# A change to a kernel

A Trainium2 kernel in raw Bass. Each change is traced through the code before it is run; then its result is given, and at the end why.

## The inputs

From the reference program:

~~~python
D_MODEL = 2048
BATCH = 1
SEQ = 256
DEPTH = 2
N_HEADS = 32
HEAD_DIM = 64
SWA_KV_HEADS = 4
SWA_WINDOW = 128
Q_BLOCK = 128
NSA_KV_HEADS = 4
CMP_LEN = 32
CMP_STRIDE = 16
CMP_HIDDEN = 512
SEL_LEN = 64
SEL_TOPK = 16
NSA_WINDOW = 512
D_FF = 5632
CONV_WIDTH = 3
RMS_EPS = 1e-6
MASK_VALUE = -1e30
FORCE_VALUE = 1e30
N_MIXERS = 2
N_SWA_LAYERS = (DEPTH + 1) // 2
N_NSA_LAYERS = DEPTH // 2
SWA_IN = N_HEADS * HEAD_DIM + 2 * SWA_KV_HEADS * HEAD_DIM
NSA_IN = N_HEADS * HEAD_DIM + 6 * NSA_KV_HEADS * HEAD_DIM + 3 * N_HEADS
F32 = jnp.float32
kernel_name = 'hybrid_swa_sink_nsa_convffn'
_drawn_inputs = setup_inputs
def setup_inputs(seed: int = 0) -> dict:
    key = jax.random.key(seed)
    ks = iter(jax.random.split(key, 32))
    def rnd(shape, scale):
        return jax.random.normal(next(ks), shape, jnp.float32) * scale
    HD = N_HEADS * HEAD_DIM
    return {
        'x': rnd((BATCH, SEQ, D_MODEL), 1.0),
        'norm_g': 1.0 + rnd((DEPTH, 4, D_MODEL), 0.02),
        'swa_w_in': rnd((N_SWA_LAYERS, D_MODEL, SWA_IN), D_MODEL ** -0.5),
        'swa_b_in': rnd((N_SWA_LAYERS, SWA_IN), 0.02),
        'swa_sinks': rnd((N_SWA_LAYERS, N_HEADS), 0.5),
        'swa_w_o': rnd((N_SWA_LAYERS, HD, D_MODEL), HD ** -0.5),
        'swa_b_o': rnd((N_SWA_LAYERS, D_MODEL), 0.02),
        'nsa_w_in': rnd((N_NSA_LAYERS, D_MODEL, NSA_IN), D_MODEL ** -0.5),
        'nsa_cmp_pe': rnd((N_NSA_LAYERS, 2, CMP_LEN, HEAD_DIM), 0.1),
        'nsa_cmp_w1': rnd((N_NSA_LAYERS, 2, CMP_LEN * HEAD_DIM, CMP_HIDDEN), (CMP_LEN * HEAD_DIM) ** -0.5),
        'nsa_cmp_b1': rnd((N_NSA_LAYERS, 2, CMP_HIDDEN), 0.02),
        'nsa_cmp_w2': rnd((N_NSA_LAYERS, 2, CMP_HIDDEN, HEAD_DIM), CMP_HIDDEN ** -0.5),
        'nsa_cmp_b2': rnd((N_NSA_LAYERS, 2, HEAD_DIM), 0.02),
        'nsa_w_o': rnd((N_NSA_LAYERS, HD, D_MODEL), HD ** -0.5),
        'ffn_w_gate': rnd((DEPTH, D_MODEL, D_FF), D_MODEL ** -0.5),
        'ffn_w_up': rnd((DEPTH, D_MODEL, D_FF), D_MODEL ** -0.5),
        'ffn_conv_w': rnd((DEPTH, CONV_WIDTH, D_FF), CONV_WIDTH ** -0.5),
        'ffn_conv_b': rnd((DEPTH, D_FF), 0.02),
        'ffn_w_down': rnd((DEPTH, D_FF, D_MODEL), D_FF ** -0.5),
    }
def setup_inputs(seed=0):
    import zlib
    import numpy as np
    out = dict(_drawn_inputs(seed))
    spreads = {}
    factors = {'nsa_cmp_b1': 6.862, 'nsa_cmp_b2': 4.131, 'ffn_conv_b': 3.557}
    for name, (base, spread) in spreads.items():
        noise = np.random.default_rng([zlib.crc32(name.encode()), seed]).standard_normal(out[name].shape)
        drawn = base * np.exp(spread * noise) if base else spread * noise
        out[name] = jnp.asarray(drawn.astype(out[name].dtype))
    for name, factor in factors.items():
        out[name] = (out[name] * factor).astype(out[name].dtype)
    return out
~~~

## The kernel

This version passes the check below. Parts that the changes do not touch are left out, as marked.

~~~python
from contextlib import ExitStack
import numpy as np
import concourse.bass as bass
from concourse import mybir
F32 = mybir.dt.float32
F32R = mybir.dt.float32r
ALU = mybir.AluOpType
ACT = mybir.ActivationFunctionType
P = 128
S = 256
D = 2048
F = 5632
HD = 64
NH = 32
GROUPS = 4
HPG = NH // GROUPS
KT = D // P
FT = F // P
UNIT = 512
UT = UNIT // P
NF = F // UNIT
CK = 2
CW = CK * UNIT
RING = 4
CH = KT // CK
CHF = FT // CK
FC = CK * P
WINDOW = 128
CMP_LEN, CMP_STRIDE = 32, 16
NC = (S - CMP_LEN) // CMP_STRIDE + 1
EPS = 1e-6
FAR = 1e30
NO_KEY = 1e20
CAUSAL = S // 2 * 3
TT = S // P
NP = 16
KV0, Q0, O0, FF0, DN0 = 0, 1, 5, 9, 31
KC1, KS1, KW1, WK1, WV1, Q1, O1, FF1, DN1 = 35, 36, 37, 38, 39, 40, 44, 48, 70
UNITS = 74
LAG = 2
FIRST_SLOT = 3
LAST_SLOT = 47
PAIR_ORDER = [(0, c) for c in range(6)] + [(1, c) for c in range(6)] + [(0, 6), (0, 7), (1, 6), (1, 7)]
IDLE_PRODUCTS = 11
OUT_PARTS = [(0, 2), (2, 4), (4, 6), (6, 7), (7, 8)]
def first_chunk(u):
    longer = min(max(u - DN0, 0), 4) + min(max(u - DN1, 0), 4)
    return CH * u + (CHF - CH) * longer
CHUNKS = first_chunk(UNITS)
def end_of(u):
    return first_chunk(u) + 14 if u in (O0, O1) else first_chunk(u + 1)
# ... lines 52 to 55 left out
def attention_items(layer):
    if layer == 0:
        return [(i, "swa") for i in range(HPG)]
    return [(0, "cmp")] + [(2 * p + h, k) for p in range(HPG // 2) for k in ("sel", "win") for h in range(2)]
# ... lines 60 to 66 left out
    final = 2 * (per + LAG + 1) - 1
    at = [[[] for _ in range(slots)] for _ in range(GROUPS - 1)] + [[[] for _ in range(LAST_SLOT + 1)]]
# ... lines 69 to 77 left out
def build_program(nc, x, gains, stream, b_in, b_o, sinks, conv, pe, b1, w2, b2k, b2v, w_gates, out):
    with ExitStack() as ctx:
        def sb(name, shape, dt=F32, c=ctx):
            return c.enter_context(nc.sbuf_tensor(name, [P] + shape if isinstance(shape, list) else shape, dt))
        def sem(name):
            return ctx.enter_context(nc.semaphore(name))
        sets = [ctx.enter_context(nc.psum_tensor(f"set{i}", [P, UT, 512], F32)) for i in range(2)]
# ... lines 85 to 87 left out
        norm_banks = [sets[0], sets[1], sets[0], sets[1], sets[1]]
        raw = sb("raw", [RING, CW])
        whi = sb("whi", [RING, CW], F32R)
        wlo = sb("wlo", [RING, CW], F32R)
        x_sb = sb("x_sb", [CH, TT, FC])
# ... lines 93 to 98 left out
        g_sb = sb("g_sb", [8, KT])
# ... lines 100 to 104 left out
        sq_x = sb("sq_x", [TT, 4])
        sq_y = sb("sq_y", [TT, 4])
        sq_total = sb("sq_total", [TT])
        root = sb("root", [TT])
        r_token = sb("r_token", [TT])
        sinks_sb = sb("sinks_sb", [NH])
        neg_sinks = sb("neg_sinks", [NH])
# ... lines 112 to 118 left out
            hs = sb("hs", [KT, 2 * S], F32R, c)
# ... lines 120 to 166 left out
            bias = sb("bias", [HPG, CAUSAL], F32, c)
# ... lines 168 to 190 left out
        rows = nc.dram_tensor("rows", [5, D], F32, kind="Internal").ap()
        raw_in = [sem(f"raw_in{i}") for i in range(RING)]
        hi_ready, lo_ready, chunk_used = sem("hi_ready"), sem("lo_ready"), sem("chunk_used")
        half_ready, evacuated = sem("half_ready"), sem("evacuated")
# ... lines 195 to 201 left out
        x_half, x_half_turned, h_hi_half, h_half = sem("x_half"), sem("x_half_turned"), sem("h_hi_half"), sem("h_half")
        x_ready, x_turned, h_hi_ready, h_ready = sem("x_ready"), sem("x_turned"), sem("h_hi_ready"), sem("h_ready")
        x_squared, y_squared, total_sq = sem("x_squared"), sem("y_squared"), sem("total_sq")
        root_ready, r_ready, diag_ready = sem("root_ready"), sem("r_ready"), sem("diag_ready")
        r_spread, rnorm_ready = sem("r_spread"), sem("rnorm_ready")
        y_first, y_scaled = sem("y_first"), sem("y_scaled")
        k_dup_ready, v_turned, v_ready = sem("k_dup_ready"), sem("v_turned"), sem("v_ready")
        bias_ready = sem("bias_ready")
        scores_ready, scores_read, exp_ready = sem("scores_ready"), sem("scores_read"), sem("exp_ready")
        total_ready, recip_ready, probs_ready = sem("total_ready"), sem("recip_ready"), sem("probs_ready")
# ... lines 212 to 228 left out
        N_CONST = 9
        def items_before(layer, g=0):
            return (0 if layer == 0 else GROUPS * HPG) + g * len(attention_items(layer))
        def bias_before(layer):
            return 0 if layer == 0 else HPG + 3 * HPG
        def turn_bank(c, kt):
            return 2 if c == 0 and kt == 1 else c % 2
        def h_before(n):
            return 0 if n == 0 else CH * (n + 1)
        def group_pair(layer, m):
            return divmod(m, len(attention_pairs(layer)))
# ... lines 240 to 246 left out
        def items_through(layer, m):
            return item(layer, m, -1) + 1
# ... lines 249 to 258 left out
        PAIRS = [GROUPS * len(attention_pairs(layer)) for layer in range(2)]
        def set_of(u):
            if u in (KV0, KC1, KW1, WV1):
                return 1
            if Q0 <= u <= O0 or Q1 <= u <= O1 or u in (KS1, WK1):
                return 0
            base = next(b for b in (DN1, FF1, O1, DN0, FF0, O0) if u >= b)
            return (u - base) % 2
        def before_in_set(u):
            for v in range(u - 1, -1, -1):
                if set_of(v) == set_of(u):
                    return v
            return None
# ... lines 272 to 431 left out
        @block.tensor
        def _(pe):
            mm = nc.tensor.matmul
            def chunk(c, last_c, g, slot, u, rhs, width, kt0, at, tile_before=None, spread=0):
                w = width
                for j in range(CK):
                    first, final = c == 0 and j == 0, c == last_c and j == CK - 1
                    r = rhs(kt0 + j)
                    def high(t):
                        cols = slice(j * UNIT + t * P, j * UNIT + (t + 1) * P)
                        return mm(sets[set_of(u)][:, t, 0:2 * w], whi[:, slot, cols], r, start=first, stop=final)
                    def low(t):
                        cols = slice(j * UNIT + t * P, j * UNIT + (t + 1) * P)
                        return mm(sets[set_of(u)][:, t, w:2 * w], wlo[:, slot, cols], r[:, 0:w], start=False, stop=False)
                    for t in range(UT + 1):
                        if t < UT:
                            if tile_before and t % CK == 0:
                                tile_before(c * UT + j * CK + t // CK)
                            if c == 0 and j == 0 and at is not None:
                                pe.wait_ge(evacuated, at + t)
                            if c == 0 and j == 0 and t == UT - 1 and spread:
                                pe.wait_ge(rnorm_ready, spread + 1)
                            if j == 0 and t == 0:
                                pe.wait_ge(lo_ready, g + 1)
                        if final:
                            if t < UT:
                                low(t)
                            if t > 0:
                                last = high(t - 1)
                        else:
                            if t < UT:
                                high(t)
                            if t > 0:
                                last = low(t - 1)
                last.then_inc(chunk_used, 1)
            def unit(u, source, lp=None, width=S, waits=None, tile_before=None, after_chunk=None, spread=0):
                n = CH
                v = before_in_set(u)
                more_g, more_e = (lp[0] * lp[1], lp[0] * lp[2]) if lp else (0, 0)
                at = None if v is None else more_e + (UT * v + 1)
                for c in range(n):
                    g0 = first_chunk(u) + c
                    if waits:
                        waits(c)
                    chunk(c, n - 1, more_g + g0, g0 % RING, u, lambda kt: source[:, kt, :], width, CK * c, at,
                          tile_before, spread)
                    if after_chunk:
                        after_chunk(c)
            def token_chunk(u, k, source, c, g, tile_before=None):
                n = CHF if source is hid else CH
                for j in range(CK):
                    kt = CK * c + j
                    cols = slice(j * UNIT, (j + 1) * UNIT)
                    first, final = c == 0 and j == 0, c == n - 1 and j == CK - 1
                    turns = [(t, i) for t in range(TT) for i in range(3)] if final else \
                        [(t, i) for i in range(3) for t in range(TT)]
                    for m, (t, i) in enumerate(turns):
                        if tile_before and m % 3 == 0:
                            tile_before(j * CK + m // 3)
                        if first and i == 0:
                            pe.wait_ge(evacuated, UT * (u - 1))
                        if j == 0 and m == 0:
                            pe.wait_ge(lo_ready, g + 1)
                        part = slice(S * (i == 2) + t * P, S * (i == 2) + (t + 1) * P)
                        w = wlo if i == 1 else whi
                        ins = mm(sets[0][:, CK * (k % 2) + t, :], source[:, kt, part], w[:, g % RING, cols],
                                 start=first and i == 0, stop=final and i == 2)
                        if final and t == 0 and i == 2:
                            ins.then_inc(y_first, 1)
                ins.then_inc(chunk_used, 1)
            def token_unit(u, k, source, waits=None):
                for c in range(CHF if source is hid else CH):
                    if waits:
                        waits(c)
                    token_chunk(u, k, source, c, first_chunk(u) + c)
            def output_pair(u, waits, before):
                for n, (k, c) in enumerate(PAIR_ORDER):
                    waits(c)
                    token_chunk(u + k, k, os_, c, first_chunk(u) + n,
                                (lambda tile, n=n: before(n * UT + tile)) if n * UT <= LAST_SLOT else None)
            def turn_x(n, c):
                if n == 0:
                    pe.wait_ge(x_in[c], 16)
                    if c >= 2:
                        pe.wait_ge(x_copied, c - 1)
                elif n < 4 and c == 0:
                    pe.wait_ge(x_half, n)
                else:
                    pe.wait_ge(x_ready, CH * n + c + 1)
                if n == 4 and c >= UT:
                    pe.wait_ge(out_ready, c - UT + 1)
                for kt in range(CK):
                    for t in range(TT):
                        if kt == 1 and t == 0 and c == 0 and 1 <= n < 4:
                            ins.then_inc(x_half_turned, 1)
                            pe.wait_ge(x_ready, CH * n + 1)
                        if n == 0:
                            o = norm_banks[n][:, c % 2, t * S + kt * P:t * S + (kt + 1) * P]
                            src = xT[:, c * CK + kt, t * P:(t + 1) * P]
                        else:
                            o = norm_banks[n][:, c % UT if n == 4 else turn_bank(c, kt), kt * S + t * P:kt * S + (t + 1) * P]
                            src = x_sb[:, c, t, kt * P:(kt + 1) * P]
                        ins = nc.tensor.transpose(o, src, ident[:])
                ins.then_inc(x_turned, 1)
            def h_waits(n):
                def waits(c):
                    if n > 0 and c == 0:
                        pe.wait_ge(h_half, n)
                        return
                    if c + 1 < CH:
                        turn_x(n, c + 1)
                    if n == 0 and c == 6:
                        spread_r(0)
                    pe.wait_ge(h_ready, h_before(n) + c + 1)
                return waits
            def mid_chunk(n):
                def before(tile):
                    if tile == CK:
                        turn_x(n, 1)
                        pe.wait_ge(h_ready, h_before(n) + 1)
                return before
            def keep_busy():
                for _ in range(IDLE_PRODUCTS):
                    mm(sets[1][:, UT - 1, 0:P], ones[:], ident[:], start=True, stop=True)
            def spread_r(n):
                if n == 0:
                    pe.wait_ge(post_in, 32)
                    nc.tensor.transpose(norm_banks[0][0:5 * KT, UT - 1, S:S + P], post_sb[:].rearrange("p a b -> p (a b)"),
                                        ident[:])
                pe.wait_ge(diag_ready, n + 1)
                mm(norm_banks[n][:, UT - 1, 0:S], ones[:], diag[:].rearrange("p a b -> p (a b)"), start=True,
                   stop=True).then_inc(r_spread, 1)
# ... lines 564 to 754 left out
            for layer in range(2):
                q0, o0, ff, dn = ((Q0, O0, FF0, DN0), (Q1, O1, FF1, DN1))[layer]
                n = 2 * layer
                if layer == 0:
                    pe.wait_ge(filled, 5)
                    turn_x(n, 0)
                    unit(KV0, hs, waits=h_waits(n))
                else:
                    turn_x(n, 0)
                    unit(KC1, hs, waits=h_waits(n), tile_before=mid_chunk(n))
                    spread_r(n)
                    unit(KS1, hs, spread=n)
                    unit(KW1, hs)
                    compress_unit(WK1, 0, after_wk)
                    compress_unit(WV1, 1, after_wv)
                q_unit(q0, waits=scaled_waits if layer == 0 else None, after_chunk=after_q0(layer))
                if layer == 1:
                    pe.wait_ge(kc_ready, 1)
# ... lines 773 to 779 left out
                output_pair(o0, o_waits, attention(layer, GROUPS - 1))
                for k in range(2, 4):
                    token_unit(o0 + k, k, os_)
                keep_busy()
                n = 2 * layer + 1
                turn_x(n, 0)
                unit(ff, hs, waits=h_waits(n), tile_before=mid_chunk(n))
                spread_r(n)
                unit(ff + 1, hs, spread=n)
                with pe.Fori(0, NF - 1) as f:
# ... lines 790 to 795 left out
                        pe.wait_ge(hid_ready, NF * layer + NF - 2)
                for k in range(4):
                    token_unit(dn + k, k, hid, hid_waits if k == 0 else None)
                if layer == 0:
                    keep_busy()
            for c in range(CH):
                turn_x(4, c)
        @block.scalar
        def _(act):
            A = nc.scalar.activation
            def split(g0, more=0, turn=0):
                slot = g0 % RING
                act.wait_ge(raw_in[slot], turn + 16 * (g0 // RING + 1))
                if g0 >= RING:
                    act.wait_ge(chunk_used, more + (g0 - RING + 1))
                A(whi[:, slot, :], raw[:, slot, :], ACT.Copy).then_inc(hi_ready, 1)
            def loop_terms(lp):
                return (lp[0] * lp[1], lp[0] * (lp[1] // RING * 16), lp[0] * lp[2]) if lp else (0, 0, 0)
# ... lines 814 to 827 left out
            def unit(u, evac, lp=None, done=RING, after_split=None, norm_next=False):
                more, turn, _ = loop_terms(lp)
                n = CHF if (DN0 <= u < DN0 + 4 or u >= DN1) else CH
                g0 = first_chunk(u)
                last = u == UNITS - 1
                for c in range(done, n + (0 if last else RING - 1)):
                    split(g0 + c, more, turn)
                    if after_split:
                        after_split(c)
                evac()
                if not norm_next:
                    split(g0 + n + RING - 1, more, turn)
            def load_sqrt():
                A(spare[:], eps[:], ACT.Sqrt)
            def take_root(k):
                act.wait_ge(total_sq, k + 1)
                A(root[:], sq_total[:], ACT.Sqrt, bias=eps[:], scale=1.0 / D).then_inc(root_ready, 1)
            def square_x(n, q):
                if n > 0:
                    act.wait_ge(x_ready, CH * n + CK * (q + 1))
                else:
                    act.wait_ge(x_copied, CK * (q + 1))
                for t in range(TT):
                    if q > 0:
                        act.wait_ge(x_squared, 8 * n + 2 * (q - 1) + t + 1)
                    elif n > 0:
                        act.wait_ge(y_squared, 8 * n - 1 + t)
                    A(unread[:, t, :].rearrange("p (a f) -> p a f", a=CK), x_sb[:, q * CK:(q + 1) * CK, t, :], ACT.Square,
                      accum_out=sq_x[:, t, q:q + 1]).then_inc(x_squared, 1)
            def high_of_h(n, gain, c):
                if c == 0:
                    act.wait_ge(x_half_turned, n)
                else:
                    act.wait_ge(x_turned, CH * n + c + 1)
                for kt in range(CK):
                    if c == 0 and kt == 1:
                        ins.then_inc(h_hi_half, 1)
                        act.wait_ge(x_turned, CH * n + 1)
                    ins = A(hs[:, c * CK + kt, 0:S], norm_banks[n][:, turn_bank(c, kt), kt * S:(kt + 1) * S], ACT.Copy,
                            scale=g_sb[:, gain, c * CK + kt:c * CK + kt + 1])
                ins.then_inc(h_hi_ready, 1)
            def high_of_x(c):
                act.wait_ge(x_in[c], 16)
                for kt in range(CK):
                    k = c * CK + kt
                    ins = A(hs[:, k, 0:S], xT[:, k, :], ACT.Copy, scale=g_sb[:, 0, k:k + 1])
                ins.then_inc(h_hi_ready, 1)
# ... lines 875 to 908 left out
            def prenorm(n, gain, u):
                g0 = first_chunk(u)
                for c in range(CH):
                    high_of_h(n, gain, c)
                    if 1 <= c <= 5:
                        split(g0 + c + RING - 2)
                    if 2 <= c <= 5:
                        square_x(n, c - 2)
                    if c == 6:
                        take_root(2 * n)
            def y_evac(u, n, k):
                biased = O0 <= u < O0 + 4
                def evac():
                    for t in range(TT):
                        act.wait_ge(y_first if t == 0 else chunk_used, 4 * n + k + 1 if t == 0 else end_of(u))
                        src = sets[0][:, CK * (k % 2) + t, :]
                        if biased:
                            act.wait_ge(evacuated, UT * u + CK * (t + 1))
                            src = y[:, CK * k:CK * (k + 1), t, :]
                        if k > 0:
                            act.wait_ge(y_squared, 8 * n + 2 * (k - 1) + t + 1)
                        else:
                            act.wait_ge(x_squared, 8 * n + 7 + t)
                        dst = unread[:, t, :].rearrange("p (a f) -> p a f", a=CK) if biased else unread[:, t, :]
                        A(dst, src, ACT.Square, accum_out=sq_y[:, t, k:k + 1]).then_inc(y_squared, 1)
                return evac
            def attention(layer, host):
                at = attention_steps(layer)[host]
                def copy_turned(m, h):
                    act.wait_ge(probs_turned, item(layer, m, h) + 1)
                    if pair_item(layer, m)[1] == "cmp":
                        if m > 0:
                            act.wait_ge(o_ready, items_through(layer, m - 2))
                        A(turned_c[:], ps_turned[:, 0:S], ACT.Copy).then_inc(turned_copied, 1)
                        return
                    if m >= 2:
                        act.wait_ge(o_ready, items_through(layer, m - 2))
                    A(turned[:, m % 2, h, :], ps_turned[:, 0:CAUSAL], ACT.Copy).then_inc(turned_copied, 1)
                def exponents(m, h):
                    g, n = group_pair(layer, m)
                    i, kind = attention_items(layer)[attention_pairs(layer)[n][h]]
                    if kind == "cmp":
                        act.wait_ge(cmp_step, g * 6 + 3)
                        A(probs_c[:], probs_c[:], ACT.Exp, scale=-1.0).then_inc(exp_ready, 1)
                        return
                    act.wait_ge(scores_read, item(layer, m, h) + 1)
                    b = m % 2
                    ends = (0, P, CAUSAL)
                    for t in range(TT):
                        cols = slice(ends[t], ends[t + 1])
                        ins = A(probs[:, m % LAG, h, cols], scored[:, b, h, cols], ACT.Exp, bias=neg_max[:, b, h, t:t + 1],
                                scale=-1.0, accum_out=sums[:, b, h, t:t + 1])
                    if kind == "swa":
                        ins = A(sink_e[:, b, h, :], neg_max[:, b, h, :], ACT.Exp,
                                bias=sinks_sb[:, g * HPG + i:g * HPG + i + 1])
                    ins.then_inc(exp_ready, 1)
                def pair_high(m):
                    g = group_pair(layer, m)[0]
                    p = pair_item(layer, m)[0] // 2
                    act.wait_ge(o_ready, items_through(layer, m))
                    A(os_[:, g * 4 + p, 0:S], ps_o[:, 0:S], ACT.Copy).then_inc(o_hi_ready, 1)
                def step(tile):
                    for m, h in at[tile]:
                        o = m - LAG - 1
                        if h == 1 and o >= 0 and pair_item(layer, o)[1] in ("swa", "win"):
                            pair_high(o)
                        if LAG <= m < PAIRS[layer] + LAG and h < len(pair_heads(layer, m - LAG)):
                            copy_turned(m - LAG, h)
                        if m < PAIRS[layer] and h < len(pair_heads(layer, m)):
                            exponents(m, h)
                return step
# ... lines 980 to 987 left out
            def output_pair(u, evacs, step):
                g0 = first_chunk(u)
                for tile in range(len(PAIR_ORDER) * UT):
                    if tile <= LAST_SLOT:
                        step(tile)
                    if tile >= UT and tile % UT == 0:
                        split(g0 + RING + tile // UT - 1)
                        if tile // UT == 14:
                            evacs[0]()
                evacs[1]()
                split(g0 + 2 * CH + RING - 1)
            for layer in range(2):
# ... lines 1000 to 1079 left out
                load_sqrt()
                for k in range(2, 4):
                    unit(o0 + k, y_evac(o0 + k, n, k), norm_next=k == 3)
                take_root(2 * n + 1)
                prenorm(2 * layer + 1, 4 * layer + 2, ff)
                def ffn_pair(ff, lp, f, first=False):
                    more, turn, _ = loop_terms(lp)
                    unit(ff, lambda: unit_first_half(ff, lp), lp, done=CH if first else RING)
# ... lines 1088 to 1103 left out
                load_sqrt()
                for k in range(4):
                    unit(dn + k, y_evac(dn + k, n + 1, k), norm_next=k == 3)
                take_root(2 * n + 3)
            for c in range(CH):
                act.wait_ge(x_turned, CH * 4 + c + 1)
                A(out_f[:, c * CK:(c + 1) * CK, :].rearrange("p a s -> p (a s)"), norm_banks[4][:, c % UT, :],
                  ACT.Copy).then_inc(out_ready, 1)
        @block.vector
        def _(dve):
            V = nc.vector
            def split(g0, more=0):
                slot = g0 % RING
                dve.wait_ge(hi_ready, more + (g0 + 1))
                V.tensor_tensor(wlo[:, slot, :], raw[:, slot, :], whi[:, slot, :].bitcast(F32),
                                ALU.subtract).then_inc(lo_ready, 1)
            def loop_terms(lp):
                return (lp[0] * lp[1], lp[0] * lp[2]) if lp else (0, 0)
            def unit(u, evac, lp=None, done=RING, after_split=None, norm_next=False):
                more, _ = loop_terms(lp)
                n = CHF if (DN0 <= u < DN0 + 4 or u >= DN1) else CH
                g0 = first_chunk(u)
                last = u == UNITS - 1
                for c in range(done, n + (0 if last else RING - 1)):
                    split(g0 + c, more)
                    if after_split:
                        after_split(c)
                evac()
                if not norm_next:
                    split(g0 + n + RING - 1, more)
# ... lines 1134 to 1144 left out
            def token_sum(squares, squared, value):
                dve.wait_ge(squared, value)
                V.tensor_reduce(sq_total[:], squares[:], mybir.AxisListType.X, ALU.add).then_inc(total_sq, 1)
            def token_inverse(k):
                dve.wait_ge(root_ready, k + 1)
                V.reciprocal(r_token[:], root[:]).then_inc(r_ready, 1)
                dve.wait_ge(r_ready, k + 1)
            def token_r(squares, squared, value, k):
                token_sum(squares, squared, value)
                token_inverse(k)
            def low_of_h(n, gain, c):
                dve.wait_ge(*((h_hi_half, n) if c == 0 else (h_hi_ready, h_before(n) + c + 1)))
                for kt in range(CK):
                    if c == 0 and kt == 1:
                        ins.then_inc(h_half, 1)
                        dve.wait_ge(h_hi_ready, h_before(n) + 1)
                    k = c * CK + kt
                    ins = V.scalar_tensor_tensor(hs[:, k, S:2 * S], norm_banks[n][:, turn_bank(c, kt), kt * S:(kt + 1) * S],
                                                 g_sb[:, gain, k:k + 1], hs[:, k, 0:S].bitcast(F32),
                                                 ALU.mult, ALU.subtract)
                ins.then_inc(h_ready, 1)
            def make_diag():
                for t in range(TT):
                    ins = V.tensor_scalar(diag[:, t, :], ident[:], r_token[:, t:t + 1], None, ALU.mult)
                ins.then_inc(diag_ready, 1)
# ... lines 1170 to 1232 left out
            def scale_y(u, n, k, t):
                cols = slice(k * UNIT, (k + 1) * UNIT)
                gain = gain_rows[:, cols].rearrange("p (a f) -> p a f", a=CK)
                part = y[:, CK * k:CK * (k + 1), t, :]
                dve.wait_ge(y_squared, 8 * n + 2 * k + t + 1)
                if O0 <= u < O0 + 4:
                    V.tensor_tensor(part, part, gain, ALU.mult).then_inc(y_scaled, 1)
                    return
                V.tensor_tensor(part, sets[0][:, CK * (k % 2) + t, :].rearrange("p (a f) -> p a f", a=CK), gain,
                                ALU.mult).then_inc(evacuated, CK)
            def y_evac(u, n, k):
                def evac():
                    if k == 0:
                        dve.wait_ge(rows_in, 16 * (n + 1))
                        if u == O0:
                            dve.wait_ge(bo_in, 16)
                    if O0 <= u < O0 + 4:
                        bias_row = bo_rows[:, k * UNIT:(k + 1) * UNIT].rearrange("p (a f) -> p a f", a=CK)
                        for t in range(TT):
                            dve.wait_ge(y_first if t == 0 else chunk_used, 4 * n + k + 1 if t == 0 else end_of(u))
                            V.tensor_tensor(y[:, CK * k:CK * (k + 1), t, :],
                                            sets[0][:, CK * (k % 2) + t, :].rearrange("p (a f) -> p a f", a=CK), bias_row,
                                            ALU.add).then_inc(evacuated, CK)
                    for t in range(TT if k < 3 else 1):
                        scale_y(u, n, k, t)
                return evac
            def add_y(lo, hi, done, by, f=slice(0, FC)):
                for t in range(TT):
                    ins = V.scalar_tensor_tensor(x_sb[:, lo:hi, t, f], y[:, lo:hi, t, f], r_token[:, t:t + 1],
                                                 x_sb[:, lo:hi, t, f], ALU.mult, ALU.add)
                ins.then_inc(done, by)
            def norms(n, u_last, gain, u=None):
                if n == 0:
                    dve.wait_ge(y_scaled, 7)
                else:
                    dve.wait_ge(evacuated, UT * u_last + CK)
                token_r(sq_y, y_squared, 8 * (n + 1), 2 * n + 1)
                def last_y():
                    scale_y(u_last, n, 3, 1)
                    if n == 0:
                        dve.wait_ge(y_scaled, 8)
                    else:
                        dve.wait_ge(evacuated, UT * (u_last + 1))
                if u is None:
                    for c in range(CH):
                        add_y(c, c + 1, x_ready, 1)
                        if c == 3:
                            last_y()
                    return
                g0 = first_chunk(u)
                add_y(0, 1, x_half, 1, slice(0, P))
                add_y(0, 1, x_ready, 1, slice(P, FC))
                last_y()
                low_of_h(n + 1, gain, 0)
# ... lines 1287 to 1299 left out
                split(g0 + 7)
                token_sum(sq_x, x_squared, 8 * (n + 2))
                low_of_h(n + 1, gain, 6)
                token_inverse(2 * n + 2)
                make_diag()
                low_of_h(n + 1, gain, 7)
            def spread_to_rnorm(n):
                dve.wait_ge(r_spread, n + 1)
                if n == 0:
                    V.tensor_copy(post_rows[0:5 * KT, :], norm_banks[0][0:5 * KT, UT - 1, S:S + P]).then_inc(rows_turned, 1)
                V.tensor_copy(rnorm[:], norm_banks[n][:, UT - 1, 0:S]).then_inc(rnorm_ready, 1)
                dve.wait_ge(rnorm_ready, n + 1)
            def times_r(u, t, k):
# ... lines 1313 to 1403 left out
            def output_pair(u, evacs, step):
                g0 = first_chunk(u)
                for tile in range(len(PAIR_ORDER) * UT):
                    if tile <= LAST_SLOT:
                        step(tile)
                    if tile >= UT and tile % UT == 2:
                        split(g0 + RING + tile // UT - 1)
                        if tile // UT == 14:
                            evacs[0]()
                evacs[1]()
                split(g0 + 2 * CH + RING - 1)
# ... lines 1415 to 1455 left out
                        def evac():
                            if n == 0:
                                dve.wait_ge(gate_half, 1)
                                V.tensor_tensor(gate_t[0:96, :], gate_t[0:96, :], sets[set_of(u)][0:96, 1, S:2 * S],
                                                ALU.add).then_inc(gate_summed, 1)
                                dve.wait_ge(gate_summed, 1)
                                V.tensor_tensor(gate_t[0:96, :], gate_t[0:96, :], rnorm[0:96, :],
                                                ALU.mult).then_inc(gate_scaled, 1)
                                dve.wait_ge(gate_scaled, 1)
                            dve.wait_ge(cmp_h_ready, n + 1)
                            dve.sem_inc(evacuated, UT)
# ... lines 1467 to 1505 left out
                    def evac():
                        if first:
                            spread_to_rnorm(2 * layer + 1)
                            V.memset(gate_in[:, :, 0:2], 0.0).then_inc(cleared, 1)
                            dve.wait_ge(cleared, 1 + layer)
                        add_halves(ff, lambda t: gate_in[:, t, 2:], lp)
# ... lines 1512 to 1548 left out
def kernel(**a):
# ... lines 1550 to 1560 left out
    for layer in range(2):
# ... lines 1562 to 1588 left out
    for name, v in arrays.items():
        arrays[name] = v = np.ascontiguousarray(v)
        args[name] = nc.dram_tensor(f"in_{name}", v.shape, mybir.dt.from_np(v.dtype), kind="ExternalInput").ap()
    out = nc.dram_tensor("out_y", [P, KT, S], F32, kind="ExternalOutput").ap()
# ... lines 1593 to 1597 left out
~~~

## The check

Each version is built for the chip and then run in the instruction-level simulator with its race detector on. The run must end, and the outputs must be finite and agree with the reference within bounds. A version can fail by a data race, a semaphore race, a deadlock, NaN or inf, wrong values, a read of memory that it has not written, or a refusal by the build. The simulator fills memory that was never written with NaN and refuses most reads of bytes that still belong to an earlier tile.

## Change 1, to the kernel above

~~~diff
--- before.py
+++ after.py
@@ -41,7 +41,7 @@
 FIRST_SLOT = 3
 LAST_SLOT = 47
 PAIR_ORDER = [(0, c) for c in range(6)] + [(1, c) for c in range(6)] + [(0, 6), (0, 7), (1, 6), (1, 7)]
-IDLE_PRODUCTS = 11
+IDLE_PRODUCTS = (4, 3)
 OUT_PARTS = [(0, 2), (2, 4), (4, 6), (6, 7), (7, 8)]
 def first_chunk(u):
     longer = min(max(u - DN0, 0), 4) + min(max(u - DN1, 0), 4)
@@ -105,6 +105,7 @@
         sq_x = sb("sq_x", [TT, 4])
         sq_y = sb("sq_y", [TT, 4])
         sq_total = sb("sq_total", [TT])
+        y_part = sb("y_part", [TT])
         root = sb("root", [TT])
         r_token = sb("r_token", [TT])
         sinks_sb = sb("sinks_sb", [NH])
@@ -205,6 +206,7 @@
         root_ready, r_ready, diag_ready = sem("root_ready"), sem("r_ready"), sem("diag_ready")
         r_spread, rnorm_ready = sem("r_spread"), sem("rnorm_ready")
         y_first, y_scaled = sem("y_first"), sem("y_scaled")
+        y_part_sum, y_part_ready, y_root, y_inverse = sem("y_part_sum"), sem("y_part_ready"), sem("y_root"), sem("y_inverse")
         k_dup_ready, v_turned, v_ready = sem("k_dup_ready"), sem("v_turned"), sem("v_ready")
         bias_ready = sem("bias_ready")
         scores_ready, scores_read, exp_ready = sem("scores_ready"), sem("scores_read"), sem("exp_ready")
@@ -231,8 +233,10 @@
             return (0 if layer == 0 else GROUPS * HPG) + g * len(attention_items(layer))
         def bias_before(layer):
             return 0 if layer == 0 else HPG + 3 * HPG
-        def turn_bank(c, kt):
-            return 2 if c == 0 and kt == 1 else c % 2
+        def turn_bank(c, kt, t):
+            return 2 if c == 0 and kt == 1 else t if c == 0 else c % 2
+        def turned_half(n):
+            return [norm_banks[n][:, t, t * P:(t + 1) * P] for t in range(TT)]
         def h_before(n):
             return 0 if n == 0 else CH * (n + 1)
         def group_pair(layer, m):
@@ -432,7 +436,7 @@
         @block.tensor
         def _(pe):
             mm = nc.tensor.matmul
-            def chunk(c, last_c, g, slot, u, rhs, width, kt0, at, tile_before=None, spread=0):
+            def chunk(c, last_c, g, slot, u, rhs, width, kt0, at, tile_before=None, spread=0, low_ready=0):
                 w = width
                 for j in range(CK):
                     first, final = c == 0 and j == 0, c == last_c and j == CK - 1
@@ -443,6 +447,18 @@
                     def low(t):
                         cols = slice(j * UNIT + t * P, j * UNIT + (t + 1) * P)
                         return mm(sets[set_of(u)][:, t, w:2 * w], wlo[:, slot, cols], r[:, 0:w], start=False, stop=False)
+                    if first and low_ready:
+                        pe.wait_ge(lo_ready, g + 1)
+                        for t in range(UT):
+                            if at is not None:
+                                pe.wait_ge(evacuated, at + t)
+                            mm(sets[set_of(u)][:, t, 0:w], whi[:, slot, t * P:(t + 1) * P], r[:, 0:w], start=True, stop=False)
+                            low(t)
+                        pe.wait_ge(h_half, low_ready)
+                        for t in range(UT):
+                            mm(sets[set_of(u)][:, t, w:2 * w], whi[:, slot, t * P:(t + 1) * P], r[:, w:2 * w], start=False,
+                               stop=False)
+                        continue
                     for t in range(UT + 1):
                         if t < UT:
                             if tile_before and t % CK == 0:
@@ -464,7 +480,7 @@
                             if t > 0:
                                 last = low(t - 1)
                 last.then_inc(chunk_used, 1)
-            def unit(u, source, lp=None, width=S, waits=None, tile_before=None, after_chunk=None, spread=0):
+            def unit(u, source, lp=None, width=S, waits=None, tile_before=None, after_chunk=None, spread=0, low_ready=0):
                 n = CH
                 v = before_in_set(u)
                 more_g, more_e = (lp[0] * lp[1], lp[0] * lp[2]) if lp else (0, 0)
@@ -474,30 +490,31 @@
                     if waits:
                         waits(c)
                     chunk(c, n - 1, more_g + g0, g0 % RING, u, lambda kt: source[:, kt, :], width, CK * c, at,
-                          tile_before, spread)
+                          tile_before, spread, low_ready)
                     if after_chunk:
                         after_chunk(c)
             def token_chunk(u, k, source, c, g, tile_before=None):
                 n = CHF if source is hid else CH
-                for j in range(CK):
+                if c == n - 1:
+                    turns = [(j, t, i) for t in range(TT) for j in range(CK) for i in range(3)]
+                else:
+                    turns = [(j, t, i) for j in range(CK) for i in range(3) for t in range(TT)]
+                for m, (j, t, i) in enumerate(turns):
                     kt = CK * c + j
                     cols = slice(j * UNIT, (j + 1) * UNIT)
-                    first, final = c == 0 and j == 0, c == n - 1 and j == CK - 1
-                    turns = [(t, i) for t in range(TT) for i in range(3)] if final else \
-                        [(t, i) for i in range(3) for t in range(TT)]
-                    for m, (t, i) in enumerate(turns):
-                        if tile_before and m % 3 == 0:
-                            tile_before(j * CK + m // 3)
-                        if first and i == 0:
-                            pe.wait_ge(evacuated, UT * (u - 1))
-                        if j == 0 and m == 0:
-                            pe.wait_ge(lo_ready, g + 1)
-                        part = slice(S * (i == 2) + t * P, S * (i == 2) + (t + 1) * P)
-                        w = wlo if i == 1 else whi
-                        ins = mm(sets[0][:, CK * (k % 2) + t, :], source[:, kt, part], w[:, g % RING, cols],
-                                 start=first and i == 0, stop=final and i == 2)
-                        if final and t == 0 and i == 2:
-                            ins.then_inc(y_first, 1)
+                    if tile_before and m % 3 == 0:
+                        tile_before(m // 3)
+                    if kt == 0 and i == 0:
+                        pe.wait_ge(evacuated, UT * (u - 1))
+                    if m == 0:
+                        pe.wait_ge(lo_ready, g + 1)
+                    part = slice(S * (i == 2) + t * P, S * (i == 2) + (t + 1) * P)
+                    w = wlo if i == 1 else whi
+                    final = kt == CK * n - 1 and i == 2
+                    ins = mm(sets[0][:, CK * (k % 2) + t, :], source[:, kt, part], w[:, g % RING, cols],
+                             start=kt == 0 and i == 0, stop=final)
+                    if final and t == 0:
+                        ins.then_inc(y_first, 1)
                 ins.then_inc(chunk_used, 1)
             def token_unit(u, k, source, waits=None):
                 for c in range(CHF if source is hid else CH):
@@ -515,28 +532,34 @@
                     if c >= 2:
                         pe.wait_ge(x_copied, c - 1)
                 elif n < 4 and c == 0:
-                    pe.wait_ge(x_half, n)
+                    keep_busy(0)
+                    pe.wait_ge(x_half, TT * (n - 1) + 1)
                 else:
                     pe.wait_ge(x_ready, CH * n + c + 1)
                 if n == 4 and c >= UT:
                     pe.wait_ge(out_ready, c - UT + 1)
                 for kt in range(CK):
                     for t in range(TT):
-                        if kt == 1 and t == 0 and c == 0 and 1 <= n < 4:
-                            ins.then_inc(x_half_turned, 1)
-                            pe.wait_ge(x_ready, CH * n + 1)
+                        if c == 0 and 1 <= n < 4:
+                            if kt == 0 and t == 1:
+                                ins.then_inc(x_half_turned, 1)
+                                keep_busy(1)
+                                pe.wait_ge(x_half, TT * n)
+                            if kt == 1 and t == 0:
+                                ins.then_inc(x_half_turned, 1)
+                                pe.wait_ge(x_ready, CH * n + 1)
                         if n == 0:
                             o = norm_banks[n][:, c % 2, t * S + kt * P:t * S + (kt + 1) * P]
                             src = xT[:, c * CK + kt, t * P:(t + 1) * P]
                         else:
-                            o = norm_banks[n][:, c % UT if n == 4 else turn_bank(c, kt), kt * S + t * P:kt * S + (t + 1) * P]
+                            o = norm_banks[n][:, c % UT if n == 4 else turn_bank(c, kt, t), kt * S + t * P:kt * S + (t + 1) * P]
                             src = x_sb[:, c, t, kt * P:(kt + 1) * P]
                         ins = nc.tensor.transpose(o, src, ident[:])
                 ins.then_inc(x_turned, 1)
             def h_waits(n):
                 def waits(c):
                     if n > 0 and c == 0:
-                        pe.wait_ge(h_half, n)
+                        pe.wait_ge(h_hi_half, n)
                         return
                     if c + 1 < CH:
                         turn_x(n, c + 1)
@@ -550,8 +573,8 @@
                         turn_x(n, 1)
                         pe.wait_ge(h_ready, h_before(n) + 1)
                 return before
-            def keep_busy():
-                for _ in range(IDLE_PRODUCTS):
+            def keep_busy(k):
+                for _ in range(IDLE_PRODUCTS[k]):
                     mm(sets[1][:, UT - 1, 0:P], ones[:], ident[:], start=True, stop=True)
             def spread_r(n):
                 if n == 0:
@@ -761,7 +784,7 @@
                     unit(KV0, hs, waits=h_waits(n))
                 else:
                     turn_x(n, 0)
-                    unit(KC1, hs, waits=h_waits(n), tile_before=mid_chunk(n))
+                    unit(KC1, hs, waits=h_waits(n), tile_before=mid_chunk(n), low_ready=n)
                     spread_r(n)
                     unit(KS1, hs, spread=n)
                     unit(KW1, hs)
@@ -780,10 +803,9 @@
                 output_pair(o0, o_waits, attention(layer, GROUPS - 1))
                 for k in range(2, 4):
                     token_unit(o0 + k, k, os_)
-                keep_busy()
                 n = 2 * layer + 1
                 turn_x(n, 0)
-                unit(ff, hs, waits=h_waits(n), tile_before=mid_chunk(n))
+                unit(ff, hs, waits=h_waits(n), tile_before=mid_chunk(n), low_ready=n)
                 spread_r(n)
                 unit(ff + 1, hs, spread=n)
                 with pe.Fori(0, NF - 1) as f:
@@ -796,8 +818,6 @@
                         pe.wait_ge(hid_ready, NF * layer + NF - 2)
                 for k in range(4):
                     token_unit(dn + k, k, hid, hid_waits if k == 0 else None)
-                if layer == 0:
-                    keep_busy()
             for c in range(CH):
                 turn_x(4, c)
         @block.scalar
@@ -855,15 +875,17 @@
                     A(unread[:, t, :].rearrange("p (a f) -> p a f", a=CK), x_sb[:, q * CK:(q + 1) * CK, t, :], ACT.Square,
                       accum_out=sq_x[:, t, q:q + 1]).then_inc(x_squared, 1)
             def high_of_h(n, gain, c):
-                if c == 0:
-                    act.wait_ge(x_half_turned, n)
-                else:
+                if c > 0:
                     act.wait_ge(x_turned, CH * n + c + 1)
                 for kt in range(CK):
-                    if c == 0 and kt == 1:
+                    if c == 0 and kt == 0:
+                        for t, src in enumerate(turned_half(n)):
+                            act.wait_ge(x_half_turned, TT * (n - 1) + t + 1)
+                            ins = A(hs[:, 0, t * P:(t + 1) * P], src, ACT.Copy, scale=g_sb[:, gain, 0:1])
                         ins.then_inc(h_hi_half, 1)
                         act.wait_ge(x_turned, CH * n + 1)
-                    ins = A(hs[:, c * CK + kt, 0:S], norm_banks[n][:, turn_bank(c, kt), kt * S:(kt + 1) * S], ACT.Copy,
+                        continue
+                    ins = A(hs[:, c * CK + kt, 0:S], norm_banks[n][:, turn_bank(c, kt, 0), kt * S:(kt + 1) * S], ACT.Copy,
                             scale=g_sb[:, gain, c * CK + kt:c * CK + kt + 1])
                 ins.then_inc(h_hi_ready, 1)
             def high_of_x(c):
@@ -915,7 +937,7 @@
                     if 2 <= c <= 5:
                         square_x(n, c - 2)
                     if c == 6:
-                        take_root(2 * n)
+                        take_root(n)
             def y_evac(u, n, k):
                 biased = O0 <= u < O0 + 4
                 def evac():
@@ -931,6 +953,11 @@
                             act.wait_ge(x_squared, 8 * n + 7 + t)
                         dst = unread[:, t, :].rearrange("p (a f) -> p a f", a=CK) if biased else unread[:, t, :]
                         A(dst, src, ACT.Square, accum_out=sq_y[:, t, k:k + 1]).then_inc(y_squared, 1)
+                        if k == 3:
+                            act.wait_ge(y_squared, 8 * n + 7 + t)
+                            act.wait_ge(y_part_ready, n + 1)
+                            A(root[:, t:t + 1], sq_y[:, t, 3:4], ACT.Sqrt, bias=y_part[:, t:t + 1],
+                              scale=1.0 / D).then_inc(y_root, 1)
                 return evac
             def attention(layer, host):
                 at = attention_steps(layer)[host]
@@ -1080,7 +1107,6 @@
                 load_sqrt()
                 for k in range(2, 4):
                     unit(o0 + k, y_evac(o0 + k, n, k), norm_next=k == 3)
-                take_root(2 * n + 1)
                 prenorm(2 * layer + 1, 4 * layer + 2, ff)
                 def ffn_pair(ff, lp, f, first=False):
                     more, turn, _ = loop_terms(lp)
@@ -1104,7 +1130,6 @@
                 load_sqrt()
                 for k in range(4):
                     unit(dn + k, y_evac(dn + k, n + 1, k), norm_next=k == 3)
-                take_root(2 * n + 3)
             for c in range(CH):
                 act.wait_ge(x_turned, CH * 4 + c + 1)
                 A(out_f[:, c * CK:(c + 1) * CK, :].rearrange("p a s -> p (a s)"), norm_banks[4][:, c % UT, :],
@@ -1152,6 +1177,14 @@
             def token_r(squares, squared, value, k):
                 token_sum(squares, squared, value)
                 token_inverse(k)
+            def part_of_y(n):
+                V.tensor_reduce(y_part[:], sq_y[:, :, 0:3], mybir.AxisListType.X, ALU.add).then_inc(y_part_sum, 1)
+                dve.wait_ge(y_part_sum, n + 1)
+                V.tensor_scalar(y_part[:], y_part[:], 1.0 / D, EPS, ALU.mult, ALU.add).then_inc(y_part_ready, 1)
+            def inverse_of_y(n, t):
+                dve.wait_ge(y_root, TT * n + t + 1)
+                V.reciprocal(r_token[:, t:t + 1], root[:, t:t + 1]).then_inc(y_inverse, 1)
+                dve.wait_ge(y_inverse, TT * n + t + 1)
             def low_of_h(n, gain, c):
                 dve.wait_ge(*((h_hi_half, n) if c == 0 else (h_hi_ready, h_before(n) + c + 1)))
                 for kt in range(CK):
@@ -1159,7 +1192,13 @@
                         ins.then_inc(h_half, 1)
                         dve.wait_ge(h_hi_ready, h_before(n) + 1)
                     k = c * CK + kt
-                    ins = V.scalar_tensor_tensor(hs[:, k, S:2 * S], norm_banks[n][:, turn_bank(c, kt), kt * S:(kt + 1) * S],
+                    if k == 0:
+                        for t, src in enumerate(turned_half(n)):
+                            at_t = slice(t * P, (t + 1) * P)
+                            ins = V.scalar_tensor_tensor(hs[:, 0, S:2 * S][:, at_t], src, g_sb[:, gain, 0:1],
+                                                         hs[:, 0, at_t].bitcast(F32), ALU.mult, ALU.subtract)
+                        continue
+                    ins = V.scalar_tensor_tensor(hs[:, k, S:2 * S], norm_banks[n][:, turn_bank(c, kt, 0), kt * S:(kt + 1) * S],
                                                  g_sb[:, gain, k:k + 1], hs[:, k, 0:S].bitcast(F32),
                                                  ALU.mult, ALU.subtract)
                 ins.then_inc(h_ready, 1)
@@ -1255,6 +1294,8 @@
                                             ALU.add).then_inc(evacuated, CK)
                     for t in range(TT if k < 3 else 1):
                         scale_y(u, n, k, t)
+                    if k == 2:
+                        part_of_y(n)
                 return evac
             def add_y(lo, hi, done, by, f=slice(0, FC)):
                 for t in range(TT):
@@ -1266,7 +1307,6 @@
                     dve.wait_ge(y_scaled, 7)
                 else:
                     dve.wait_ge(evacuated, UT * u_last + CK)
-                token_r(sq_y, y_squared, 8 * (n + 1), 2 * n + 1)
                 def last_y():
                     scale_y(u_last, n, 3, 1)
                     if n == 0:
@@ -1274,13 +1314,18 @@
                     else:
                         dve.wait_ge(evacuated, UT * (u_last + 1))
                 if u is None:
+                    for t in range(TT):
+                        inverse_of_y(n, t)
                     for c in range(CH):
                         add_y(c, c + 1, x_ready, 1)
                         if c == 3:
                             last_y()
                     return
                 g0 = first_chunk(u)
-                add_y(0, 1, x_half, 1, slice(0, P))
+                for t in range(TT):
+                    inverse_of_y(n, t)
+                    V.scalar_tensor_tensor(x_sb[:, 0, t, 0:P], y[:, 0, t, 0:P], r_token[:, t:t + 1], x_sb[:, 0, t, 0:P],
+                                           ALU.mult, ALU.add).then_inc(x_half, 1)
                 add_y(0, 1, x_ready, 1, slice(P, FC))
                 last_y()
                 low_of_h(n + 1, gain, 0)
@@ -1300,7 +1345,7 @@
                 split(g0 + 7)
                 token_sum(sq_x, x_squared, 8 * (n + 2))
                 low_of_h(n + 1, gain, 6)
-                token_inverse(2 * n + 2)
+                token_inverse(n + 1)
                 make_diag()
                 low_of_h(n + 1, gain, 7)
             def spread_to_rnorm(n):
~~~

### Trace

1. The hunks in order.
 - `IDLE_PRODUCTS` becomes `(4, 3)`.
 - SBUF `y_part` [P, 2] is added.
 - Four semaphores are added: `y_part_sum`, `y_part_ready`, `y_root`, `y_inverse`.
 - `turn_bank` takes `t`: chunk 0, kt 0 goes to bank t. `turned_half` names those two pieces.
 - `chunk` and `unit` gain `low_ready`, a split first product group.
 - `token_chunk` runs its last chunk with t outermost.
 - `turn_x` splits `x_half` and `x_half_turned` into two steps each and calls `keep_busy(0/1)`. `h_waits` waits for `h_hi_half`.
 - The `keep_busy()` calls outside `turn_x` go.
 - `high_of_h` and `low_of_h` read kt 0 from two banks.
 - `take_root` and `token_inverse` are renumbered, and the y roots move into `y_evac` at k == 3.
 - `part_of_y` and `inverse_of_y` are added, and `norms` uses `inverse_of_y`.

2. Half-turn counts. In `norms(n)`, each t does one `then_inc(x_half, 1)`, so norms 0, 1, 2 reach 2, 4, 6. `turn_x` for n=1 waits for 1 then 2, for n=2 for 3 then 4, for n=3 for 5 then 6. `x_half_turned` is raised at (kt 0, t 1) on the first transpose and at (kt 1, t 0) on the second. ACT waits `TT * (n - 1) + t + 1`, giving 1,2 / 3,4 / 5,6. The counts agree.

3. Do PE and ACT meet in a bank now that ACT starts after one transpose? Piece t=0 is in bank 0, piece t=1 in bank 1, and kt 1 in bank 2. `keep_busy(1)` writes `sets[1][:, 3, 0:P]`. ACT reads bank 0 while PE writes 1, 3 or 2. The written address `t*S`-free form `kt*S + t*P` at kt 0 is `t*P`, the same as `turned_half`. No shared bank.

4. When is bank 1 rewritten? `turn_x(n, 1)` uses c % 2 = 1. It is called from `mid_chunk` at tile == CK, and tile is c·4 + j·2 + t//2, so tile 2 is at j=1, t=0. The new branch handles only j=0 and skips tiles 0 and 1, where `before` does nothing. Ahead of j=1 stands `pe.wait_ge(h_half, low_ready)`, raised on DVE's t=1 read; ACT's reads preceded that through `h_hi_half`. Bank 0 is rewritten by c=2, after `h_ready`. Both closed.

5. What did the newly used bank 1 hold? For n=2 the bank set is `sets[0]`; bank 1 last held DN unit k=2, t=1. Its `scale_y` came before the `x_half` increments on DVE, and that waited for ACT's `y_squared`. Bank 2 holds k=3, t=0: also scaled before `norms` passes `evacuated, UT*u_last + CK`. Bank 3 is still read by `last_y`, but `turn_x(2, 0)` writes only banks 0 to 2. For n=1 and 3, `sets[1]` was used by the attention, two token units earlier. The bank names of the attention are partly left out, but its ACT and DVE reads precede the k=3 squares and scaling on their own queues. No overlap found.

6. Accumulation in the new branch. Each bank t gets a start product on columns 0:256, then `low(t)` on 256:512 with start=False, then `whi` times the low half on 256:512. The Trainium skill's PSUM page says the start clears the written bits of the whole 2 KiB bank, so `low(t)` overwrites and the third product adds. That equals the old high on 512 columns plus low. The next j accumulates. `last` is set at j=1. Values hold.

7. Can the branch block? FF0: v=7, so `at` is 29 and the waits run to 32; unit 8's DVE evacuations reach 36 before `x_half`. KC1: v=34, `at` is 137, up to 140. DVE issues `last_y`, reaching 140, before `low_of_h`, and `last_y` needs only ACT squares. `lo_ready` g+1 was split with the preceding unit's RING - 1 extra chunks. ACT's `high_of_h` kt 1 needs `x_turned`, which PE raises in `turn_x(n, 0)` before the unit. No cycle.

8. Are both operands ready? PE reads hs 0:256 after `h_hi_half` n, raised on the second of two ACT pieces. ScalarE is strict FIFO per the skill, and the preceding code already signals the last of a group. The low half follows `h_half` n. In DVE, `ins` at kt 1 is the t=1 piece of kt 0, so the increment stands on it.

9. `token_chunk`. With 12 turns, `m // 3` gives tiles 0..3, as `j * CK + m // 3` did. Start at kt 0, i 0 for both t, each in its own bank. In the last chunk t=0 runs j 0 and 1 for six products and signals `y_first` at kt 15 (43 for hid), i 2. Everything afterwards writes bank +1, so readers of bank +0 are free. One `y_first` per unit still gives 4n + k + 1.

10. The y sums. At k=2, DVE's `scale_y` for t=1 waits `y_squared` 8n + 6, so `sq_y[:, :, 0:3]` is complete when `part_of_y` reads it. The in-place `tensor_scalar` waits `y_part_sum` n+1. ACT's k=3 square for t brings `y_squared` to 8n + 7 + t, exactly the wait before `Sqrt`. The root is sqrt(s3/D + (s0+s1+s2)/D + EPS), the same value. ACT writes element 3 of each row, disjoint from elements 0..2, and k=3 also needs DVE splits queued behind `part_of_y`.

11. Reuse of `root`, `y_part`, `sq_y`, `r_token`. `take_root(n+1)` waits `total_sq`, which DVE raises after both `inverse_of_y` reads. The next `part_of_y` follows DVE's `y_root` waits. The next ACT writes of `sq_y` follow `y_part_ready`. `r_token[:, t:t+1]` is read after `y_inverse` 2n + t + 1; t=1's write does not touch column 0. All ordered.

12. Renumbered roots. `total_sq` now rises once per prenorm. `take_root(1)` waits 2 and makes `root_ready` 2; `token_inverse(n + 1)` with n=0 waits 2. For n=2, 4 and 4. The first norm, left out, is index 0 under either numbering. The removed `token_r` also removed a `y_squared` 8(n+1) wait; `last_y` restores it through `scale_y(…, 3, 1)`, and `y_root` covers the sums.

13. `keep_busy` targets. The n=1, 2, 3 calls sit where the earlier ones did, apart from the three products between transposes. Bank 3 of `sets[1]` receives `spread_r` or KC1's start later, on the same engine. The `u is None` path waits `y_root` 7 and 8, raised by the last DN unit. The operands of the new y-root steps are SBUF fp32, with a [P, 1] bias on the `Sqrt`, legal on ACT and DVE; `y_part` is 8 bytes per partition.

14. No fault was found. The riskiest new access is the transpose of chunk 1 into bank 1, where the second half piece was just read; `pe.wait_ge(h_half, low_ready)` closes it. The forecast is a pass, with residual doubt in the left-out callers and the attention's banks.

Verdict before the run: it passes the check (chance of passing: 86 in 100).

### Result

The version failed with a data race.

~~~text
PsumBankConflict: PSUM bank conflict (core 0): PE WRITE(set0) and the earlier DVE READ(set0) both use PSUM bank 3, partitions 0-31, and nothing orders them: the earlier instruction is DVE instruction #1490 and engine PE is only synchronized with DVE instructions through #1489.
Prior Instruction I-13747 : DVE TensorTensor out=[dt.float32@y_set+3328:[[4096, 128], [512, 2], [1, 256]]] in=[dt.float32@set0_set+1536:[[2048, 128], [1, 512]], dt.float32@gain_rows_set+1536:[[2048, 128], [1, 512]]] op=AluOpType.mult  update:S[evacuated]+=2
Current Instruction I-7332 :  PE Matmult wait:S[evacuated]>=188 out=[dt.float32@set0_set+1536:[[2048, 128], [1, 256]]] in=[dt.float32r@hs_set:[[8192, 128], [1, 256]], dt.float32r@whi_set+384:[[4096, 128], [1, 128]]] start_tensor_calc=True stop_tensor_calc=False tile_size=(128, 128) tile_position=(0, 0) 
~~~

## Trying a fix

The message has PE starting bank 3 of `set0` after `evacuated>=188`, while DVE #1490 reads that bank into `y` and only then adds 2. The value 188 is `at + t` with `at` = 4·46 + 1 and t = 3: this is FF1, unit 48, whose `before_in_set` is 46. But `token_chunk` always writes `sets[0]`, so unit 47 (k = 3) used banks 2 and 3. Its t = 1 read is `last_y`, which takes the count from 190 to 192. `x_half` comes before it. The old start waited for `h_half`, raised after `last_y`; the changed `h_waits` waits only for `h_hi_half`, from ACT. FF0 escapes because its bias adds reach 36 early, and KC1 already waits for 140. The repair must order bank 3's start after `UT * u`; waiting there leaves banks 0 to 2 free to start early.

~~~diff
--- before.py
+++ after.py
@@ -452,5 +452,5 @@
                         for t in range(UT):
                             if at is not None:
-                                pe.wait_ge(evacuated, at + t)
+                                pe.wait_ge(evacuated, UT * u if t == UT - 1 else at + t)
                             mm(sets[set_of(u)][:, t, 0:w], whi[:, slot, t * P:(t + 1) * P], r[:, 0:w], start=True, stop=False)
                             low(t)
~~~

The bank 3 waits become 36, 140 and 192 for FF0, KC1 and FF1. The last is the count that DVE #1490 itself completes, so the write follows the read. Bank 2 was read before DVE passed 190 and raised `x_half`. No cycle arises: `last_y` needs only ACT's squares, already issued, and stands before `low_of_h`. What remains is a later fault that this one hid, likely in the final norm or in left-out callers; that risk looks small. Chance of passing: 88 in 100.

The patched version passed the check.

The run bears out that bank 3's start in `FF1` lacked an order after the read that completes the count 192, and no other fault shows behind it; the patched version was not run on a chip. The patch cures the fault. It gives up only the overlap of bank 3's first products with `last_y`. Bank 2's wait stays at 187, short of the 190 that its reader reaches; the waits for `x_half` in `turn_x` are what order it.

## Why change 1 failed

The rule is in the message and the Trainium skill's PSUM page: TensorE writing and VectorE reading one bank and quadrant at once is a hardware collision, so the write needs an order after the read. The passing kernel had the same weak count, but `pe.wait_ge(h_half, n)` preceded the whole chunk. A chip could also lose y values to the overwrite, so harm is possible there (not run).

The trace in hindsight. Step 7 stopped short. It computed `at` for `FF0` and `KC1` only and tested those waits for blocking, never for whether the count covers the bank's last reader. `FF1` got no such count.

Step 5 had the decisive fact, "Bank 3 is still read by `last_y`", but tested it only against `turn_x(2, 0)`. For n=3 it looked at `sets[1]`, the transposes' banks, and not at the unit's own output banks in `sets[0]`.

The diff's replacement of `pe.wait_ge(h_half, n)` by `pe.wait_ge(h_hi_half, n)` should have prompted a list of what `h_half` had ordered. `set_of(47)` being 1, against `sets[0]` in `token_chunk`, showed the gap. Step 14's riskiest access was therefore the wrong one; the patched version leaves it as it was and passes.

To carry over. When a wait on one engine's semaphore is weakened to another engine's earlier one, list every read and write that the old wait ordered, the PSUM reads of the unit's own output banks included. Recount the remaining waits for each unit, bank by bank, where the bank bookkeeping (`set_of`) differs from the banks really used.
